# A change to a kernel

A Trainium2 kernel in raw Bass. Each change is traced through the code before it is run; then its result is given, and at the end why.

## The inputs

From the reference program:

~~~python
D_MODEL = 1024
BATCH = 1
SEQ = 512
DEPTH = 1
GLA_HEADS = 4
GLA_DK = D_MODEL // 2
GLA_DV = D_MODEL
GLA_GATE_RANK = 16
GLA_TAU = 16.0
GLA_CHUNK = 64
DSA_HEADS = 8
DSA_HEAD_DIM = 128
DSA_LATENT = 256
IDX_HEADS = 8
IDX_DIM = 64
DSA_TOPK = 256
Q_BLOCK = 128
PEER_HEADS = 8
PEER_NKEYS = 128
PEER_NEXPERTS = PEER_NKEYS * PEER_NKEYS
PEER_DKEY = 256
PEER_TOPK = 16
PEER_TOKEN_BLOCK = 128
NORM_EPS = 1e-6
IN_SIZES = (GLA_DK, GLA_DK, GLA_DV, GLA_DV, GLA_GATE_RANK,
            DSA_HEADS * DSA_HEAD_DIM, DSA_LATENT, IDX_HEADS * IDX_DIM, IDX_DIM, IDX_HEADS,
            D_MODEL, D_MODEL)
IN_TOTAL = sum(IN_SIZES)
DEPTH_2 = 2
N_MIXERS = 2
EXPAND = 2
D_INNER = EXPAND * D_MODEL
POOL_WINDOWS = (2, 4, 8, 16)
N_POOL_GROUPS = len(POOL_WINDOWS)
POOL_GROUP_DIM = D_INNER // N_POOL_GROUPS
SB_HEADS = 16
SB_QK_DIM = 64
SB_V_DIM = D_INNER // SB_HEADS
SB_QK_WIDTH = SB_HEADS * SB_QK_DIM
RMS_EPS = 1e-6
N_POOL_LAYERS = (DEPTH_2 + 1) // 2
N_SB_LAYERS = DEPTH_2 // 2
def setup_inputs(seed=0):
    out = dict(first_inputs(seed))
    for name, value in second_inputs(seed + 1).items():
        if name != "x":
            out[name + "_2"] = value
    return out
def setup_inputs(seed=0):
    import zlib
    import numpy as np
    out = dict(_drawn_inputs(seed))
    spreads = {}
    factors = {'gla_b_gate': 7.435,
     'gla_norm_g': 4.142,
     'dsa_kv_norm_g': 3.523,
     'norm_g_2': 3.241,
     'pool_scale_2': 5.688,
     'norm_f_2': 2.718}
    for name, (base, spread) in spreads.items():
        noise = np.random.default_rng([zlib.crc32(name.encode()), seed]).standard_normal(out[name].shape)
        drawn = base * np.exp(spread * noise) if base else spread * noise
        out[name] = __import__('jax').numpy.asarray(drawn.astype(out[name].dtype))
    for name, factor in factors.items():
        out[name] = (out[name] * factor).astype(out[name].dtype)
    return out
~~~

## The kernel

This version passes the check below. Parts that the changes do not touch are left out, as marked.

~~~python
import concourse.bass as bass
from concourse import mybir
P = 128
F32 = mybir.dt.float32
F32R = mybir.dt.float32r
BF16 = mybir.dt.bfloat16
U32 = mybir.dt.uint32
I32 = mybir.dt.int32
ACT = mybir.ActivationFunctionType
ALU = mybir.AluOpType
AX = mybir.AxisListType
S = 512
TT = S // P
D = 1024
KT = D // P
EPS = 1e-6
GH, GDK, GDV, CH = 4, 128, 256, 64
TAU = 16.0
DH, LAT, IH, IDD, TOPK = 8, 256, 8, 64, 128
PH, NK, PK = 8, 128, 16
ET = 8
NCHUNK = NK // ET
UH = 6
VEC_PARTS = (("b_ada", 48), ("norm1_g", 8), ("norm2_g", 8), ("final_norm_g", 8), ("gla_b_gate", 4),
             ("gla_norm_g", 8), ("dsa_kv_norm_g", 2), ("norm_g0", 8), ("norm_g1", 8), ("norm_f", 8),
             ("pool_scale", 16))
TG = 32
WINDOWS = (2, 4, 8, 16)
SBH = 16
NEG = -1e30
TAKEN = -3e38
NADA = 6 * KT
W_L1, W_G, W_ZA, W_A, W_ZB, W_B, W_O = 0, 24, 40, 48, 56, 64, 72
W_Q = 80
W_U = W_Q + PH * (2 + UH)
W_TAB = W_U + 8
W_V = W_Q + 2 * PH + NK
W_POOL = W_V + NK
W_SB = W_POOL + 64
W_END = W_SB + 64
RAW, SPLIT = 4, 2
NCONST = 20
NSMALL = 16 * 3
NSEL = 75
SEL_SHIFTED = 63
SB_REGIONS = [[(0, 0, 128), (512, 128, 384)], [(128, 128, 128), (1024, 256, 256)],
              [(256, 256, 128), (896, 384, 128)], [(384, 384, 128)]]
class Steps:
    def __init__(self, sem, *names):
        self.sem, self.names = sem, names
    def at(self, turn, name):
        return len(self.names) * turn + self.names.index(name) + 1
def lin_halves(first, count):
    return [("lin", w, part) for w in range(first, first + count) for part in range(2)]
def schedule_gla():
    main = []
    for h in range(GH):
        fill = lin_halves(W_G + 4 * h, 4)
        main += [("prep", h), *fill[0:3], ("attn", h), fill[3], ("kv", h, 0), ("kv", h, 1), fill[4], ("kv", h, 2),
                 fill[5], ("kv", h, 3), fill[6], ("o", h), fill[7], ("ms", h)]
    side = [("mask", 0)]
    for tt in range(1, TT):
        side += [("idx", tt, h) for h in range(IH)] + [("fill", tt)]
        side += [("top", tt, r) for r in range(TOPK // 8)] + [("mask", tt)]
    share = [2 if item[0] == "idx" else 1 for item in side]
    out, done = [("ckv",)], 0
    for n, item in enumerate(main):
        out.append(item)
        while done < len(side) and sum(share[:done + 1]) * len(main) <= sum(share) * (n + 1):
            out.append(side[done])
            done += 1
    return out
def schedule_dsa():
    fill = lin_halves(W_ZA, 2 * KT)
    out = [("ga", n) for n in range(KT)] + fill[:2] + [("qlat", 0)]
    done = 2
    for i in range(DH * TT + 1):
        if i < DH * TT:
            out.append(("score", i))
        if i % TT == TT - 1 and i // TT + 1 < DH:
            out.append(("qlat", i // TT + 1))
        if done < len(fill):
            out.append(fill[done])
            done += 1
        if i >= 1:
            out.append(("pt", i - 1))
            if i % TT == 0:
                out += [("out", i // TT - 1), ("oval", i // TT - 1)]
    return out
def build(nc, io):
    base = 16512
    def sb(name, shape, dt, kb):
        return nc.alloc_sbuf_tensor_at(name, shape, dt, offset=base + int(kb * 1024))
    xT = sb("xT", [P, KT, S], F32, 0)
    ah = sb("ah", [P, KT, S], F32R, 16)
    al = sb("al", [P, KT, S], F32R, 32)
    raw = [sb(f"raw{i}", [P, D], F32, 48 + 4 * i) for i in range(RAW)]
    wh = [sb(f"wh{i}", [P, D], F32R, 64 + 4 * i) for i in range(SPLIT)]
    wl = [sb(f"wl{i}", [P, D], F32R, 72 + 4 * i) for i in range(SPLIT)]
    cpos = [80.0]
    def const(name, shape, dt=F32):
        n = 1
        for d in shape[1:]:
            n *= d
        size = n * (2 if dt == BF16 else 4)
        t = sb(name, shape, dt, cpos[0])
        cpos[0] += (size + 31) // 32 * 32 / 1024
        return t
    ident = const("ident", [P, P])
    ones = const("ones", [P, P])
# ... lines 111 to 164 left out
    bh = sb("bh", [P, KT, S], F32R, 137)
    bl = sb("bl", [P, KT, S], F32R, 153)
    qlat = sb("qlat", [P, 2, S], F32, 169)
# ... lines 168 to 203 left out
    ch = sb("ch", [P, KT, S], F32R, 89)
    cl = sb("cl", [P, KT, S], F32R, 105)
    dh = sb("dh", [P, KT, S], F32R, 121)
    dl = sb("dl", [P, KT, S], F32R, 137)
# ... lines 208 to 213 left out
    SW = 1280
# ... lines 215 to 224 left out
    psum = nc.alloc_psum_tensor("psum", [P, 8, S], F32)
# ... lines 226 to 229 left out
    gate_table = nc.dram_tensor("gate_table", (S // TG, P, NK * TG), F32, kind="Internal").ap()
    act_table = nc.dram_tensor("act_table", (NK, P, S), F32, kind="Internal").ap()
    sem = nc.alloc_semaphore
# ... lines 233 to 239 left out
    tile_done = sem("tile_done")
    evacuated = sem("evacuated")
# ... lines 242 to 251 left out
    GP = Steps(sem("gla_pe"), "gate", "attn", "ket", "kv0", "kv1", "kv2", "kv3", "o", "ms")
    GA = Steps(sem("gla_act"), "abs", "exp", "ln", "eb", "enb", "ekd", "ket", "sq0", "sq1", "lnms", "rstd")
    GD = Steps(sem("gla_dve"), "min", "logalpha", "cumsum", "dif", "qd", "ki", "ke", "attn",
               *[f"s{c}" for c in range(1, 8)], "og0", "og1", "y0", "y1")
    CP = Steps(sem("ckv_pe"), "ms", "iw", "ckvn")
    CA = Steps(sem("ckv_act"), "sq0", "sq1", "ln", "rstd", "n0", "n1")
    CD = Steps(sem("ckv_dve"), "c0", "c1", "iw")
    idx_mm, idx_relu, idx_acc = sem("idx_mm"), sem("idx_relu"), sem("idx_acc")
    top_step = sem("top_step")
    ga_hi, ga_lo = sem("ga_hi"), sem("ga_lo")
    uk_here = [sem("uk_here0"), sem("uk_here1")]
    DP_q, DP_s, DP_t, DP_o, DP_v = sem("qlat_mm"), sem("logit_mm"), sem("probT_mm"), sem("olat_mm"), sem("oval_mm")
    DA_q, DA_e, DA_n, DA_o, DA_v = sem("qlat_out"), sem("prob_exp"), sem("prob_norm"), sem("olat_out"), sem("oval_out")
    DD = Steps(sem("dsa_dve"), "bias", "logit", "max", "inv")
    pT_out = sem("probT_out")
    y_step, y_hi, y_lo = sem("y_step"), sem("y_hi"), sem("y_lo")
    db_hi, db_lo = sem("dsaout_hi"), sem("dsaout_lo")
    pq_out, ps_mm = sem("pq_out"), sem("ps_mm")
    sel = sem("sel_step")
    sel_exp = sem("sel_exp")
    sT_mm, sT_step = sem("slotT_mm"), sem("slotT_step")
    HOT = Steps(sem("hot_step"), "key1", "key2", "gates")
    table_mm, table_out = sem("table_mm"), sem("table_out")
    table_stored = [sem("table_stored0"), sem("table_stored1")]
    act_stored = [sem(f"act_stored{j}") for j in range(4)]
    chunk_here = [sem("chunk_here0"), sem("chunk_here1")]
    e_mul, e_hi, e_lo = sem("e_mul"), sem("e_hi"), sem("e_lo")
    pl_step, pl_hi, pl_lo = sem("pool_step"), sem("pool_hi"), sem("pool_lo")
    pw_y, pw_hi, pw_lo = sem("pooly"), sem("pooly_hi"), sem("pooly_lo")
    SB = {name: sem("sb_" + name) for name in ("qk", "cum", "o",
                                               "abs", "exp", "ln", "hi", "a", "yhi", "zabs", "zexp", "zln", "zsig",
                                               "lb", "lo", "mask", "losplit", "sum", "amask", "zlog", "silu", "y", "ylo")}
    def groups(eng, count, body):
        if count == 1:
            body(0)
        else:
            with eng.Fori(0, count) as g:
                body(g)
    def item_of(table, index):
        return table[bass.ds(index, 1), :, :].rearrange("a p n -> p (a n)")
    PL_END, n = [], 0
    for half in range(2):
        for t in range(8):
            n += 2 * half + t // 4 + 1 + 3
            PL_END.append(n)
    SEQ_G, SEQ_D = schedule_gla(), schedule_dsa()
    block_cm = nc.Block()
    block = block_cm.__enter__()
    lin_segments = [("w_in", 0, W_L1, W_A), ("w_branch_a", 0, W_A, W_ZB), ("w_in", W_A, W_ZB, W_B),
                    ("w_branch_b", 0, W_B, W_O), ("w_out", 0, W_O, W_Q)]
    @block.sync
    def _(sp):
        def load(table, first, count, w, width=D):
            def four(g):
                for j in range(RAW):
                    sp.wait_ge(weights_split, w + 4 * g + j - RAW + 1)
                    sp.dma_start(raw[j][:, 0:width], item_of(table, first + 4 * g + j)).then_inc(raw_here[j], 16)
            groups(sp, count // RAW, four)
        sp.dma_start(cb[:, :], io["c"].broadcast_to([P, D])).then_inc(c_here, 16)
        for i in range(4):
            sp.dma_start(ada_first[:, i, :, :], io["w_ada"][4 * i:4 * i + 4].rearrange("t p n -> p t n"))\
                .then_inc(ada_first_here[i], 16)
        for j in range(RAW):
            sp.dma_start(raw[j][:, :], item_of(io["w_in"], j)).then_inc(raw_here[j], 16)
        load(io["w_in"], RAW, W_A - RAW, RAW)
        for name, first, w, end in lin_segments[1:]:
            load(io[name], first, end - w, w)
        with sp.Fori(0, PH) as h:
            for t in range(2 + UH):
                table, at = (io["peer_w_q"], 2 * h + t) if t < 2 else (io["peer_u"], UH * h + t - 2)
                sp.wait_ge(weights_split, W_Q + (2 + UH) * h + t - RAW + 1)
                sp.dma_start(raw[t % RAW][:, :], item_of(table, at)).then_inc(raw_here[t % RAW], 16)
        load(io["peer_u"], PH * UH, NK - PH * UH, W_U)
        load(io["peer_v"], 0, NK, W_V)
        for half in range(2):
            w = W_POOL + 32 * half
            load(io["pool_w_in"], 16 * half, 16, w)
            load(io["pool_w"], 8 * half, 8, w + 16, width=D // 2)
            load(io["pool_w_out"], 8 * half, 8, w + 24)
        for half in range(2):
            w = W_SB + 32 * half
            load(io["sb_w_in"], 24 * half, 24, w)
            load(io["sb_w_out"], 8 * half, 8, w + 24)
    @block.gpsimd
    def _(pool):
        steps = [
            pool.memset(ident[:, :], 0.0), pool.memset(ones[:, :], 1.0), pool.memset(strict[:, :], 1.0),
            pool.memset(block_causal[:, :], 1.0), pool.memset(neg[:, :], NEG),
            pool.memset(chunk_start[:, :], 1.0), pool.memset(zero[:, :], 0.0), pool.memset(eps[:, :], EPS),
            pool.memset(one[:, :], 1.0),
            pool.iota(iota_row[:, :], pattern=[[1, P]], base=0, channel_multiplier=0,
                      allow_small_or_imprecise_dtypes=True),
            pool.iota(iota16[:, :], pattern=[[1, PK]], base=0, channel_multiplier=0,
                      allow_small_or_imprecise_dtypes=True),
            pool.iota(relpos[:, :], pattern=[[1, 896]], base=-384, channel_multiplier=-1,
                      allow_small_or_imprecise_dtypes=True),
        ]
        for ins in steps:
            ins.then_inc(const_pool, 1)
        n = len(steps)
        pool.wait_ge(const_pool, n)
        for ins in (
            pool.affine_select(out=ident[:, :], in_=ident[:, :], compare_op=ALU.not_equal, fill=1.0, base=0,
                               pattern=[[-1, P]], channel_multiplier=1),
            pool.affine_select(out=strict[:, :], in_=strict[:, :], compare_op=ALU.is_gt, fill=0.0, base=0,
                               pattern=[[1, P]], channel_multiplier=-1),
            pool.affine_select(out=block_causal[:, :], in_=block_causal[:, :], compare_op=ALU.is_ge, fill=0.0,
                               base=0, pattern=[[1, P]], channel_multiplier=-1),
            pool.memset(chunk_start[:, :].rearrange("p (c t) -> p c t", t=CH)[:, :, 0:1], 0.0),
        ):
            ins.then_inc(const_pool, 1)
        pool.wait_ge(const_pool, n + 4)
        pool.memset(block_causal[0:CH, CH:P], 0.0).then_inc(const_pool, 1)
        pool.tensor_tensor(trilr[:, :], ones[:, :], strict[:, :], ALU.subtract).then_inc(const_pool, 1)
        pool.wait_ge(const_pool, n + 6)
        pool.tensor_tensor(trilr[:, :], trilr[:, :].bitcast(F32), ident[:, :], ALU.subtract).then_inc(const_pool, 1)
        pool.tensor_tensor(onesr[:, :], ones[:, :], zero[:, 0:1].broadcast_to([P, P]), ALU.add)\
            .then_inc(const_pool, 1)
        assert n + 8 == NCONST
        def split(w, j, g, width, first=False):
            s = j % SPLIT
            pool.wait_ge(raw_here[j], 16 * (g + 1))
            if not first:
                pool.wait_ge(tile_done, w - SPLIT + 1)
            pool.tensor_tensor(wh[s][:, 0:width], raw[j][:, 0:width], zero[:, 0:1].broadcast_to([P, width]),
                               ALU.add).then_inc(split_step, 1)
            pool.wait_ge(split_step, w + 1)
            pool.tensor_tensor(wl[s][:, 0:width], raw[j][:, 0:width], wh[s][:, 0:width].bitcast(F32),
                               ALU.subtract).then_inc(weights_split, 1)
        for j in range(RAW):
            split(j, j, 0, D, first=j < SPLIT)
        for w, count, width in [(RAW, W_POOL + 16 - RAW, D), (W_POOL + 16, 8, D // 2), (W_POOL + 24, 24, D),
                                (W_POOL + 48, 8, D // 2), (W_POOL + 56, W_END - W_POOL - 56, D)]:
            with pool.Fori(0, count // RAW) as g:
                for j in range(RAW):
                    split(w + 4 * g + j, j, w // 4 + g, width)
    @block.tensor
    def _(pe):
        def products(out, whi, wlo, ahi, alo, start, stop):
            pe.matmul(out, whi, ahi, start=start, stop=False, skip_group_check=True)
            pe.matmul(out, whi, alo, start=False, stop=False, skip_group_check=True)
            return pe.matmul(out, wlo, ahi, start=False, stop=stop, skip_group_check=True)
        def lin(w, j, hi, lo, k0=0, kt=KT, free=True, part=None, ready=None):
            if part != 1:
                pe.wait_ge(weights_split, w + 1)
                if free:
                    pe.wait_ge(evacuated, w - 3)
            s = j % SPLIT
            ks = range(kt) if part is None else range(kt // 2 * part, kt // 2 * (part + 1))
            for k in ks:
                if ready is not None:
                    pe.wait_ge(ready[0], ready[1] + k + 1)
                cols = slice(P * k, P * k + P)
                mm = products(acc[j], wh[s][:, cols], wl[s][:, cols], hi[:, k0 + k, :], lo[:, k0 + k, :],
                              k == 0, k == kt - 1)
            if part != 0:
                mm.then_inc(tile_done, 1)
        def lin_start(w, hi, lo, sem, base, free=True):
            for j in range(4):
                lin(w + j, j, hi, lo, free=free, ready=(sem, base) if j == 0 else None)
        def lin_loop(w, count, hi, lo):
            def four(g):
                for j in range(4):
                    lin(w + 4 * g + j, j, hi, lo)
            groups(pe, count // 4, four)
        def lin_tokens(w, turns, hi, lo):
            def turn(g):
                for j in range(4):
                    pe.wait_ge(weights_split, w + 4 * g + j + 1)
                    if j == 0:
                        pe.wait_ge(evacuated, w + 4 * g)
# ... lines 423 to 437 left out
        def norm(o):
            for k in range(KT):
                pe.wait_ge(nsq_done, KT * o + k + 1)
                pe.matmul(aux[0], ones[:, :], nsq[:, k % 2, :], start=k == 0, stop=k == KT - 1)\
                    .then_inc(nmm_done, 1)
        pe.wait_ge(const_pool, NCONST)
        norm(0)
        lin_start(0, ah, al, nlo_done, 0, free=False)
# ... lines 446 to 449 left out
        for item in SEQ_G:
# ... lines 451 to 490 left out
            elif kind == "kv":
                h, t = item[1:]
                if t == 0:
                    pe.wait_ge(GA.sem, GA.at(h, "ket"))
                    pe.wait_ge(GD.sem, GD.at(h, "attn"))
                    if h:
                        pe.wait_ge(GA.sem, GA.at(h - 1, "rstd"))
# ... lines 498 to 525 left out
            elif kind == "idx":
# ... lines 527 to 530 left out
                else:
                    pe.wait_ge(evacuated, W_G)
                    pe.wait_ge(CD.sem, CD.at(0, "iw"))
                rows = slice(IDD * (h % 2), IDD * (h % 2) + IDD)
                pe.matmul(aux[3][:, 0:P * (tt + 1)], iq[rows, h // 2, P * tt:P * tt + P],
                          ik[rows, 0:P * (tt + 1)], start=True, stop=True).then_inc(idx_mm, 1)
        for item in SEQ_D:
# ... lines 538 to 546 left out
            elif kind == "qlat":
# ... lines 548 to 551 left out
                elif h == 0:
                    pe.wait_ge(GA.sem, GA.at(GH - 1, "rstd"))
                    pe.wait_ge(idx_relu, 3 * IH)
                    pe.wait_ge(evacuated, W_ZA)
                for c in range(2):
                    mm = pe.matmul(aux[2 + c], uk[:, h % 2, P * c:P * c + P], qk[:, h, :], start=True, stop=True)
# ... lines 558 to 580 left out
            elif kind == "out":
                h = item[1]
                pe.wait_ge(pT_out, TT * (h + 1))
                if h + 1 < DH:
                    pe.wait_ge(DA_q, h + 2)
                for c in range(2):
                    for b in range(TT):
                        mm = pe.matmul(aux[2 + c][:, P * b:S], ckvn[:, b, P * c:P * c + P], pT[:, b, P * b:S],
                                       start=b == 0, stop=b == TT - 1, skip_group_check=True)
                mm.then_inc(DP_o, 1)
            elif kind == "oval":
                h = item[1]
                pe.wait_ge(DA_o, h + 1)
                for c in range(2):
                    mm = pe.matmul(aux[2], uv[:, h % 2, c, :], olat[:, c, :], start=c == 0, stop=c == 1)
                mm.then_inc(DP_v, 1)
        lin_loop(W_ZB, 8, ah, al)
        pe.wait_ge(db_lo, KT)
        lin_loop(W_B, 8, bh, bl)
        lin_start(W_O, ah, al, y_lo, 0)
        lin_loop(W_O + 4, 4, ah, al)
        norm(1)
        for h in range(PH):
            w = W_Q + (2 + UH) * h
            for t in range(3):
                lin(w + t, t, ah, al, ready=(nlo_done, KT) if h == t == 0 else None)
            for side in range(2):
                pe.wait_ge(evacuated, w + side + 1)
                if h >= 2:
                    pe.wait_ge(sel, NSEL * (h - 2) + 24)
                for t in range(TT):
                    mm = pe.matmul(aux[2 * (h % 2) + side][:, P * t:P * t + P], pq[:, h % 2, side, P * t:P * t + P],
                                   keys[:, side, :], start=True, stop=True)
                mm.then_inc(ps_mm, 1)
            for t in range(3, 2 + UH):
                lin(w + t, t % 4, ah, al)
        lin_loop(W_U, 4, ah, al)
        pe.wait_ge(sel, NSEL * PH)
        for part in range(3):
            for t in range(TT):
                mm = pe.transpose(aux[part][:, P * t:P * t + P], slots[:, part, t, :], ident[:, :])
            mm.then_inc(sT_mm, 1)
        lin_loop(W_U + 4, 4, ah, al)
        pe.wait_ge(sT_step, 8)
        def table(g, first):
            for b in range(8):
                lin(W_TAB + 8 * g + b, b % 4, ah, al)
# ... lines 628 to 640 left out
        lin_loop(W_V - 8, 8, ah, al)
        def experts(g, first=False, last=False):
            for e in range(2 * ET):
                v = W_V + 2 * ET * g + e
# ... lines 645 to 649 left out
                for d in range(KT):
                    cols = slice(P * d, P * d + P)
                    mm = products(psum[:, (d + 4) % 8, :], wh[e % 2][:, cols], wl[e % 2][:, cols], eh[:, e % 4, :],
                                  el[:, e % 4, :], first and e == 0, last and e == 2 * ET - 1)
                mm.then_inc(tile_done, 1)
        experts(0, first=True)
        with pe.Fori(1, NCHUNK // 2 - 1) as g:
            experts(g)
        experts(NCHUNK // 2 - 1, last=True)
        norm(2)
        norm(3)
        for half in range(2):
            w = W_POOL + 32 * half
            lin_start(w, ah, al, nlo_done, 2 * KT)
            lin_loop(w + 4, 12, ah, al)
            for n in range(8):
                if n % 4 == 0:
                    pe.wait_ge(pl_lo, 8 * half + n + 4)
                lin(w + 16 + n, n % 4, ch, cl, k0=n // 4 * 4, kt=4)
            pe.wait_ge(pw_lo, 8 * half + 8)
            lin_loop(w + 24, 8, dh, dl)
        norm(4)
        def scores(i):
            hd = i % 8
            rows = slice(64 * (hd % 2), 64 * (hd % 2) + 64)
            q, k = sqk[rows, hd // 2, :], sqk[rows, 4 + hd // 2, :]
            if i:
                pe.wait_ge(SB["lo"], i)
            for b in range(TT):
                for at, c0, n in SB_REGIONS[b]:
                    mm = pe.matmul(aux3[:, at:at + n], k[:, P * b:P * b + P], q[:, c0:c0 + n],
                                   start=True, stop=True, skip_group_check=True)
            mm.then_inc(SB["qk"], 1)
        for half in range(2):
            w = W_SB + 32 * half
            lin_start(w, ah, al, nlo_done, 3 * KT)
            lin_loop(w + 4, 4, ah, al)
            pe.wait_ge(evacuated, w + 8)
            scores(8 * half)
            lin_tokens(w + 8, 2, ah, al)
            pe.wait_ge(evacuated, w + 16)
            for hd in range(8):
# ... lines 692 to 695 left out
                if i:
                    pe.wait_ge(SB["sum"], i)
                plan = [(trilr, b, b) for b in range(TT)] + [(onesr, b, c) for b in range(TT) for c in range(b + 1, TT)]
                sums = []
# ... lines 700 to 707 left out
                for n, (mat, src, to, m) in enumerate(sums):
                    mm = pe.matmul(acc3[:, to:to + m], mat[:, :], src, start=banks[n] not in banks[:n],
                                   stop=banks[n] not in banks[n + 1:], skip_group_check=True)
                mm.then_inc(SB["cum"], 1)
                pe.wait_ge(weights_split, w + 16 + hd + 1)
                pe.wait_ge(evacuated, w + 16 + hd)
                s = hd % SPLIT
                for kk in range(KT):
                    cols = slice(P * kk, P * kk + P)
                    mm = products(acc[0], wh[s][:, cols], wl[s][:, cols], ah[:, kk, :], al[:, kk, :],
                                  kk == 0, kk == KT - 1)
                mm.then_inc(tile_done, 1)
                pe.wait_ge(SB["amask"], i + 1)
                if i:
                    pe.wait_ge(SB["y"], i)
                for b in range(TT):
                    for at, c0, n in SB_REGIONS[b]:
                        mm = pe.matmul(aux[3][:, c0:c0 + n], sv[:, b, P * hd:P * hd + P], sa[:, at:at + n],
                                       start=at == 0, stop=b == TT - 1, skip_group_check=True)
                mm.then_inc(SB["o"], 1)
            pe.wait_ge(SB["ylo"], 8 * half + 8)
            lin_loop(w + 24, 8, ch, cl)
        norm(5)
    @block.scalar
    def _(act):
        def evac(w, j, dst, func=ACT.Copy, done=None, scale=1.0):
            act.wait_ge(tile_done, w + 1 if done is None else done)
            act.activation(dst, acc[j], func, scale=scale).then_inc(evacuated, 1)
        def evac_loop(w, count, dst, func=ACT.Copy, scale=1.0):
            def four(g):
                for j in range(4):
                    evac(w + 4 * g + j, j, dst[:, bass.ds(4 * g + j, 1), :].rearrange("p a n -> p (a n)"), func,
                         scale=scale)
            if count == 4:
                for j in range(4):
                    evac(w + j, j, dst[:, j, :], func, scale=scale)
            else:
                groups(act, count // 4, four)
        def evac_tokens(w, turns, dst):
            for g in range(turns):
                for j in range(4):
                    evac(w, j, dst[:, j, S * g:S * g + S], done=w + 4 * g + 4)
        def log_exp():
            act.preload_act_table_set("natural_log_exp_and_others")
        def inverse_root(log, out, total, count, log_done, turn, done):
            act.activation(log, total, ACT.Ln, scale=1.0 / count, bias=eps[:, :]).then_inc(log_done, 1)
            act.wait_ge(log_done, turn)
            act.activation(out, log, ACT.Exp, scale=-0.5).then_inc(done, 1)
        def norm(o, ready, base, split=None, shift=None, per=1):
            for k in range(KT):
                act.wait_ge(ready, base if ready is xin_here else base + per * (k + 1))
                if k >= 2 or o:
                    act.wait_ge(nmm_done, KT * o + k - 1)
                act.activation(nsq[:, k % 2, :], xT[:, k, :], ACT.Square).then_inc(nsq_done, 1)
            act.wait_ge(nmm_done, KT * o + KT)
            inverse_root(nlog[:, :], nrs[:, :], aux[0], D, nln_done, o + 1, ninv_done)
            if shift is not None:
                act.wait_ge(ada_done, split + 1)
            if split is not None:
                for k in range(KT):
                    act.wait_ge(nxn_done, KT * split + k + 1)
                    act.activation(ah[:, k, :], nxn[:, k % 2, :], ACT.Identity,
                                   bias=zero[:, 0:1] if shift is None else shift[:, k:k + 1]).then_inc(nhi_done, 1)
        act.dma_start(xT[:, :, :], io["x"]).then_inc(xin_here, 16)
        for dst, name in ((vec, "vec"), (gwu, "gla_w_gate_up"), (keys, "peer_sub_keys")):
# ... lines 773 to 782 left out
        for w, dst in enumerate(outs):
            evac(w, w % 4, dst, done=w // 4 * 4 + 4 if 12 <= w < 20 else None)
            if w < 16:
                act.wait_ge(ada_used, 16 + 2 * max(w - 2, 0))
# ... lines 787 to 789 left out
        for item in SEQ_G:
            kind = item[0]
            if kind == "ckv":
                act.wait_ge(evacuated, 4)
                for k in range(2):
                    act.activation(gt1[:, k, :], ckv[:, k, :], ACT.Square).then_inc(CA.sem, 1)
                act.wait_ge(CP.sem, CP.at(0, "ms"))
                inverse_root(nlog[:, :], nrs[:, :], aux[0], LAT, CA.sem, CA.at(0, "ln"), CA.sem)
                act.wait_ge(CP.sem, CP.at(0, "ckvn"))
                for b in range(2):
                    act.activation(ckvn[:, 2 * b:2 * b + 2, :].rearrange("p a n -> p (a n)"), psum[:, 5 + b, :],
                                   ACT.Copy).then_inc(CA.sem, 1)
            elif kind == "lin":
                w, part = item[1:]
                h, r = divmod(w - W_G, 4)
                if part == 0 or r == 0:
                    continue
                if r == 1:
                    for n in range(2):
                        evac(w - 1 + n, (w - 1 + n) % 4, gr[:, 2 * h + n, :], ACT.Silu)
                    log_exp()
                else:
                    act.wait_ge(GD.sem, GD.at(h, "ke"))
                    evac(w, w % 4, qk[:, 2 * h + r - 2, :])
            elif kind == "prep":
                h = item[1]
                act.wait_ge(GP.sem, GP.at(h, "gate"))
                if h:
                    act.wait_ge(GD.sem, GD.at(h - 1, "y1"))
                act.activation(gt1[:, 0, :], aux[0], ACT.Abs, bias=VEC["gla_b_gate"][:, h:h + 1])\
                    .then_inc(GA.sem, 1)
                act.wait_ge(GA.sem, GA.at(h, "abs"))
                act.activation(gt1[:, 0, :], gt1[:, 0, :], ACT.Exp, scale=-1.0).then_inc(GA.sem, 1)
                act.wait_ge(GA.sem, GA.at(h, "exp"))
                act.activation(gt1[:, 0, :], gt1[:, 0, :], ACT.Ln, bias=one[:, :]).then_inc(GA.sem, 1)
                act.wait_ge(GD.sem, GD.at(h, "cumsum"))
                act.activation(geb[:, :], gb[:, :], ACT.Exp, scale=1.0 / TAU).then_inc(GA.sem, 1)
                act.activation(gki[:, :], gb[:, :], ACT.Exp, scale=-1.0 / TAU).then_inc(GA.sem, 1)
                act.wait_ge(GD.sem, GD.at(h, "dif"))
                act.activation(gke[:, :], gke[:, :], ACT.Exp, scale=1.0 / TAU).then_inc(GA.sem, 1)
            elif kind == "attn":
                h = item[1]
                act.wait_ge(GP.sem, GP.at(h, "ket"))
# ... lines 833 to 838 left out
            elif kind == "ms":
                h = item[1]
                act.wait_ge(GP.sem, GP.at(h, "ms"))
                inverse_root(gki[:, :], gke[:, :], aux[2], GDV, GA.sem, GA.at(h, "lnms"), GA.sem)
            elif kind == "idx":
# ... lines 844 to 848 left out
                    act.wait_ge(idx_acc, i - 1)
                act.activation(rel[:, i % 2, 0:n], aux[3][:, 0:n], ACT.Relu, scale=IDD ** -0.5).then_inc(idx_relu, 1)
        def load_head(h):
            act.dma_start(uk[:, h % 2, :], io["dsa_w_uk"][h]).then_inc(uk_here[h % 2], 16)
            act.dma_start(uv[:, h % 2, :, :], io["dsa_w_uv"][h]).then_inc(uk_here[h % 2], 16)
        act.wait_ge(GD.sem, GD.at(GH - 1, "y1"))
        load_head(0)
        load_head(1)
        for item in SEQ_D:
            kind = item[0]
            if kind == "ga":
                n = item[1]
                act.activation(bh[:, n, :], gr[:, n, :], ACT.Copy).then_inc(ga_hi, 1)
            elif kind == "lin":
                w, part = item[1:]
                if w < W_A and part and w % 2:
                    act.wait_ge(ga_lo, w - W_ZA + 1)
                    for n in (w - 1, w):
                        evac(n, n % 4, gr[:, n - W_ZA, :], ACT.Sigmoid)
                    log_exp()
            elif kind == "qlat":
                h = item[1]
                act.wait_ge(DP_q, h + 1)
                for c in range(2):
                    ins = act.activation(qlat[:, c, :], aux[2 + c], ACT.Copy)
                ins.then_inc(DA_q, 1)
            elif kind == "score":
                i = item[1]
                n = P * (i % TT + 1)
                act.wait_ge(DD.sem, DD.at(i, "max"))
                act.activation(prob[:, i % 2, 0:n], prob[:, i % 2, 0:n], ACT.Exp, bias=rowstat[:, 0, i:i + 1],
# ... lines 880 to 897 left out
        for n in range(KT):
            act.activation(bh[:, n, :], qk[:, n, :], ACT.Copy).then_inc(db_hi, 1)
        evac_loop(W_ZB, 8, zb, ACT.Sigmoid)
        for n in range(KT):
# ... lines 902 to 904 left out
        norm(1, evacuated, W_O, split=1, shift=shift2)
        def gelu(w, bank, u, j, turn, first=False):
            if not first:
                act.wait_ge(act_stored[j], 16 * turn)
            evac(w, bank, act_out[:, j, :], ACT.Gelu)
            act.wait_ge(evacuated, w + 1)
            act.dma_start(item_of(act_table, u), act_out[:, j, :]).then_inc(act_stored[j], 16)
        for h in range(PH):
            for side in range(2):
# ... lines 914 to 916 left out
                if h >= 2:
                    act.wait_ge(ps_mm, 2 * (h - 2) + side + 1)
                evac(w, w % 4, pq[:, h % 2, side, :])
            for t in range(UH):
# ... lines 921 to 927 left out
        U_TAB = PH * UH + 8
        def load_acts(half, c):
            act.dma_start(act_in[:, half, :, :], act_table[bass.ds(ET * c, ET)].rearrange("e p n -> p e n"))\
                .then_inc(chunk_here[half], 16)
        def load_gates(half, c):
            act.dma_start(gt[:, half, :, :],
                          gate_table.rearrange("g p (c n) -> c p g n", c=NCHUNK)[bass.ds(c, 1)]
                          .rearrange("a p g n -> p (a g) n")).then_inc(chunk_here[half], 16)
# ... lines 936 to 939 left out
        load_acts(1, 1)
        def table(g, first):
            for b in range(8):
                gelu(W_TAB + 8 * g + b, b % 4, U_TAB + 8 * g + b, b % 4, U_TAB // 4 + 2 * g + b // 4)
# ... lines 944 to 957 left out
        for u in range(NK - 8, NK):
# ... lines 959 to 963 left out
            gelu(W_V - NK + u, u % 4, u, u % 4, u // 4)
        def experts(g, first=False, last=False):
            for half in range(2):
                for e in range(ET * half, ET * half + ET):
# ... lines 968 to 977 left out
        experts(0, first=True)
# ... lines 979 to 982 left out
        norm(2, evacuated, W_V, per=NK // KT)
        norm(3, nout_done, 0, split=2)
        for half in range(2):
            w = W_POOL + 32 * half
            act.wait_ge(evacuated, w)
            for n in range(8):
# ... lines 989 to 993 left out
                act.wait_ge(pl_step, PL_END[i])
                act.activation(ch[:, n, :], um[:, n % 2, :], ACT.Copy).then_inc(pl_hi, 1)
            evac_loop(w + 8, 8, zs, ACT.Silu)
            for n in range(8):
                act.wait_ge(evacuated, w + 17 + n)
                act.activation(dh[:, n, :], um[:, n % 2, :], ACT.Copy).then_inc(pw_hi, 1)
        log_exp()
        norm(4, evacuated, W_SB - 8, split=3)
        def y_high(i):
            act.wait_ge(SB["y"], i + 1)
            act.activation(ch[:, i % 8, :], sy[:, :], ACT.Copy).then_inc(SB["yhi"], 1)
        for half in range(2):
            w = W_SB + 32 * half
# ... lines 1007 to 1009 left out
            for hd in range(-1, 8):
# ... lines 1011 to 1025 left out
                if hd >= 0:
                    act.wait_ge(SB["sum"], i + 1)
                    if i:
                        act.wait_ge(SB["o"], i)
# ... lines 1030 to 1053 left out
    def _(dve):
        def tt(out, a, b, op):
            return dve.tensor_tensor(out, a, b, op)
        def stt(out, a, s, b, op0, op1):
            return dve.scalar_tensor_tensor(out=out, in0=a, scalar=s, in1=b, op0=op0, op1=op1)
        def norm(o, gain, split=None, shift=None, dst=None, out=0):
            dve.wait_ge(ninv_done, o + 1)
            for k in range(KT + 1):
                if split is None:
                    if k < KT:
                        stt(dst[:, k, :], xT[:, k, :], gain[:, k:k + 1], nrs[:, :], ALU.mult, ALU.mult)\
                            .then_inc(nout_done, 1)
                    continue
                if k < KT:
                    if k >= 2:
                        dve.wait_ge(nlo_done, KT * split + k - 1)
                    stt(nxn[:, k % 2, :], xT[:, k, :], gain[:, k:k + 1], nrs[:, :], ALU.mult, ALU.mult)\
                        .then_inc(nxn_done, 1)
                if k:
                    dve.wait_ge(nhi_done, KT * split + k)
                    stt(al[:, k - 1, :], nxn[:, (k - 1) % 2, :], zero[:, 0:1] if shift is None else shift[:, k - 1:k],
                        ah[:, k - 1, :].bitcast(F32), ALU.add, ALU.subtract).then_inc(nlo_done, 1)
        dve.wait_ge(csil_done, 1)
        def modulate(tile, n):
            dve.tensor_tensor_reduce(out=tile, in0=tile, in1=cb[:, :], scale=1.0, scalar=0.0, op0=ALU.mult,
                                     op1=ALU.add, accum_out=ada_sum[:, n:n + 1]).then_inc(ada_used, 1)
        def modulation(a, z, turn):
            dve.wait_ge(ada_used, z)
            tt(ada[:, a:z], ada_sum[:, a:z], VEC["b_ada"][:, a:z], ALU.add).then_inc(ada_done, 1)
            dve.wait_ge(ada_done, turn)
# ... lines 1084 to 1106 left out
        def chain(ins):
            top[0] += 1
            ins.then_inc(top_step, 1)
            dve.wait_ge(top_step, top[0])
        for item in SEQ_G:
            kind = item[0]
            if kind == "ckv":
# ... lines 1114 to 1118 left out
                dve.tensor_scalar(iwn[:, :, :], aux[3].rearrange("p (t n) -> p t n", t=TT)[:, :, 32:32 + IH],
                                  IH ** -0.5, None, ALU.mult).then_inc(CD.sem, 1)
                dve.wait_ge(CD.sem, CD.at(0, "c1"))
                dve.memset(gat[:, :, :], 0.0).then_inc(const_vec, 1)
                dve.wait_ge(const_vec, 7)
                dve.wait_ge(evacuated, W_G)
            elif kind == "prep":
                h = item[1]
# ... lines 1127 to 1145 left out
            elif kind == "attn":
                h = item[1]
                dve.wait_ge(GP.sem, GP.at(h, "attn"))
                dve.copy_predicated(gat[:, :, :], block_causal[:, :].bitcast(U32).unsqueeze(1).broadcast_to([P, TT, P]),
                                    aux[1].rearrange("p (t n) -> p t n", t=TT)).then_inc(GD.sem, 1)
            elif kind == "kv":
                h, t = item[1:]
                dve.wait_ge(GP.sem, GP.at(h, f"kv{t}"))
                for c in range(2 * t, min(2 * t + 2, 7)):
                    new = aux[2 - c % 2][:, 0:GDV]
# ... lines 1156 to 1161 left out
            elif kind == "ms":
                h = item[1]
                dve.wait_ge(GA.sem, GA.at(h, "rstd"))
                dve.wait_ge(evacuated, W_G + 4 * h + 2)
                for v in range(2):
                    stt(gt1[:, v, :], aux[1 - v], VEC["gla_norm_g"][:, 2 * h + v:2 * h + v + 1], gke[:, :],
# ... lines 1168 to 1192 left out
            elif kind == "mask":
                t = item[1]
                n = P * (t + 1)
                if t == 0:
                    chain(dve.memset(maskneg[:, 0, 0:P], 0.0))
                else:
                    chain(dve.tensor_scalar(maskneg[:, t, 0:n], score[:, 0:n], -1e38, NEG, ALU.is_ge, ALU.mult))
                chain(dve.copy_predicated(maskneg[:, t, P * t:P * t + P], strict[:, :].bitcast(U32), neg[:, :]))
        for item in SEQ_D:
            kind = item[0]
            if kind == "ga":
                n = item[1]
                dve.wait_ge(ga_hi, n + 1)
                tt(bl[:, n, :], gr[:, n, :], bh[:, n, :].bitcast(F32), ALU.subtract).then_inc(ga_lo, 1)
            elif kind == "lin":
                w, part = item[1:]
                if w >= W_A and part:
                    n = w - W_A
                    if n == 0:
                        dve.wait_ge(evacuated, W_A)
                    dve.wait_ge(tile_done, w + 1)
                    tt(gr[:, n, :], acc[w % 4], gr[:, n, :], ALU.mult).then_inc(evacuated, 1)
            elif kind == "score":
                i = item[1]
                h, t = divmod(i, TT)
                n = P * (t + 1)
                if i:
                    dve.wait_ge(DD.sem, DD.at(i - 1, "logit"))
                stt(tneg[:, 0:n], relpos[:, 384 - P * t:384 - P * t + n], 2.0 ** -(h + 1), maskneg[:, t, 0:n],
                    ALU.mult, ALU.add).then_inc(DD.sem, 1)
                dve.wait_ge(DD.sem, DD.at(i, "bias"))
                dve.wait_ge(DP_s, i + 1)
# ... lines 1225 to 1241 left out
        for n in range(KT):
            dve.wait_ge(db_hi, n + 1)
            tt(bl[:, n, :], qk[:, n, :], bh[:, n, :].bitcast(F32), ALU.subtract).then_inc(db_lo, 1)
        dve.wait_ge(evacuated, W_B)
        for n in range(KT + 1):
            if n < KT:
# ... lines 1248 to 1260 left out
        for h in range(PH):
            n = [NSEL * h]
            def step(ins):
                n[0] += 1
                return ins.then_inc(sel, 1)
            def settle():
                dve.wait_ge(sel, n[0])
            pairs = [(side, t) for side in range(2) for t in range(TT)]
            scores = [psum[:, 4 + 2 * (h % 2) + side, :] for side in range(2)]
            dve.wait_ge(ps_mm, 2 * h + 2)
            for side, t in pairs:
                step(dve.max(topv[:, side, t, 0:8], scores[side][:, P * t:P * t + P]))
# ... lines 1273 to 1331 left out
        for part in range(2):
            dve.wait_ge(sT_mm, part + 1)
            dve.tensor_copy(slotT[:, part, :], aux[part]).then_inc(sT_step, 1)
        dve.wait_ge(sT_mm, 3)
        dve.tensor_copy(gpart[:, 0, :], aux[2]).then_inc(sT_step, 1)
        for part in range(2):
            dve.wait_ge(sT_step, 3 + 2 * part)
            dve.tensor_copy(gp16[:, part, :], gpart[:, part, :]).then_inc(sT_step, 1)
            dve.wait_ge(sT_step, 4 + 2 * part)
            tt(gpart[:, part + 1, :], gpart[:, part, :], gp16[:, part, :], ALU.subtract).then_inc(sT_step, 1)
        dve.wait_ge(sT_step, 7)
        dve.tensor_copy(gp16[:, 2, :], gpart[:, 2, :]).then_inc(sT_step, 1)
        dve.wait_ge(sT_step, 8)
        def one_hots(g, first):
            iota8 = iota_row[:, :].unsqueeze(1).broadcast_to([P, 8, P])
            for b in range(8):
# ... lines 1348 to 1388 left out
        for half in range(2):
            w = W_POOL + 32 * half
            for n in range(8):
# ... lines 1392 to 1411 left out
                dve.wait_ge(pl_hi, i + 1)
                tt(cl[:, n, :], m, ch[:, n, :].bitcast(F32), ALU.subtract).then_inc(pl_lo, 1)
            dve.wait_ge(evacuated, w + 16)
            for n in range(8):
                m = um[:, n % 2, :]
                dve.wait_ge(tile_done, w + 17 + n)
                stt(m, acc[n % 4], VEC["pool_scale"][:, 8 * half + n:8 * half + n + 1], zs[:, n, :], ALU.mult, ALU.mult)\
                    .then_inc(evacuated, 1)
                dve.wait_ge(pw_hi, 8 * half + n + 1)
                tt(dl[:, n, :], m, dh[:, n, :].bitcast(F32), ALU.subtract).then_inc(pw_lo, 1)
            for n in range(8):
                dve.wait_ge(tile_done, w + 25 + n)
                tt(xT[:, n, :], acc[n % 4], xT[:, n, :], ALU.add).then_inc(evacuated, 1)
        norm(4, VEC["norm_g1"], split=3)
        def y_low(i):
            dve.wait_ge(SB["yhi"], i + 1)
            tt(cl[:, i % 8, :], sy[:, :], ch[:, i % 8, :].bitcast(F32), ALU.subtract).then_inc(SB["ylo"], 1)
        diag = strict[:, :].unsqueeze(1).broadcast_to([P, TT, P])
        for half in range(2):
            w = W_SB + 32 * half
            for hd in range(-1, 8):
                i = 8 * half + hd
                n = i + 1
                if hd >= 0:
                    dve.wait_ge(SB["cum"], i + 1)
                    tt(slb[i % 2][:, :], acc3, slb[i % 2][:, :], ALU.add).then_inc(SB["sum"], 1)
                if hd < 7:
                    dve.wait_ge(SB["ln"], n + 1)
# ... lines 1440 to 1459 left out
                if hd >= 0:
# ... lines 1461 to 1466 left out
                    if i:
                        dve.wait_ge(SB["ylo"], i)
                    tt(sy[:, :], aux[3], zs[:, 1, :], ALU.mult).then_inc(SB["y"], 1)
            y_low(8 * half + 7)
# ... lines 1471 to 1475 left out
def _tiles(w):
    k, n = w.shape[0] // 128, w.shape[1] // 128
    return w.reshape(k, 128, n, 128).transpose(2, 1, 0, 3).reshape(n, 128, k * 128)
def _token_tiles(w):
    n = w.shape[1] // 512
    return w.reshape(4, 2, 128, n, 512).transpose(3, 0, 2, 1, 4).reshape(4 * n, 128, 1024)
def _columns(v):
    return v.reshape(-1, 128).T
# ... lines 1484 to 1531 left out
def kernel(**inputs):
# ... lines 1533 to 1537 left out
    for name, a in _layout({k: _np.asarray(v) for k, v in inputs.items()}).items():
        a = _np.ascontiguousarray(a)
        arrays[f"in_{name}"] = a
        io[name] = nc.dram_tensor(f"in_{name}", a.shape, mybir.dt.from_np(a.dtype), kind="ExternalInput").ap()
    io["out"] = nc.dram_tensor("out", (128, 8, 512), F32, kind="ExternalOutput").ap()
# ... lines 1543 to 1547 left out
~~~

## The check

Each version is built for the chip and then run in the instruction-level simulator with its race detector on. The run must end, and the outputs must be finite and agree with the reference within bounds. A version can fail by a data race, a semaphore race, a deadlock, NaN or inf, wrong values, a read of memory that it has not written, or a refusal by the build. The simulator fills memory that was never written with NaN and refuses most reads of bytes that still belong to an earlier tile. The race detector takes semaphore waits and drains, with what follows from them, as order. Queue order serves between TensorE's matmuls and transposes, except in the row-tile case below; on another engine it does not order a compute instruction's write after an earlier compute instruction's read, whatever the distance. It also counts as data races, when nothing orders them, two engines on one PSUM bank and 32-partition quadrant, reads included; two matmuls from different row tiles of one tiling mode into one bank and quadrant; and two Pool instructions in which different Q7 cores both read or both write the same 16 partitions, the cores being counted from each operand's start partition. A wait on an engine's compute instruction covers its earlier compute instructions. Most reads of SBUF or PSUM bytes last written under another tensor's name are refused, padding included.

## Change 1, to the kernel above

~~~diff
--- before.py
+++ after.py
@@ -39,6 +39,7 @@
 W_SB = W_POOL + 64
 W_END = W_SB + 64
 RAW, SPLIT = 4, 2
+PARTS = 4
 NCONST = 20
 NSMALL = 16 * 3
 NSEL = 75
@@ -50,14 +51,15 @@
         self.sem, self.names = sem, names
     def at(self, turn, name):
         return len(self.names) * turn + self.names.index(name) + 1
-def lin_halves(first, count):
-    return [("lin", w, part) for w in range(first, first + count) for part in range(2)]
+def lin_parts(first, count):
+    return [("lin", w, part) for w in range(first, first + count) for part in range(PARTS)]
 def schedule_gla():
     main = []
     for h in range(GH):
-        fill = lin_halves(W_G + 4 * h, 4)
-        main += [("prep", h), *fill[0:3], ("attn", h), fill[3], ("kv", h, 0), ("kv", h, 1), fill[4], ("kv", h, 2),
-                 fill[5], ("kv", h, 3), fill[6], ("o", h), fill[7], ("ms", h)]
+        fill = iter(lin_parts(W_G + 4 * h, 4))
+        for item, parts in ((("prep", h), 5), (("attn", h), 2), (("kv", h, 0), 1), (("kv", h, 1), 1), (("kv", h, 2), 1),
+                            (("kv", h, 3), 1), (("o", h), 2), (("ms", h), 3)):
+            main += [item] + [next(fill) for _ in range(parts)]
     side = [("mask", 0)]
     for tt in range(1, TT):
         side += [("idx", tt, h) for h in range(IH)] + [("fill", tt)]
@@ -71,22 +73,24 @@
             done += 1
     return out
 def schedule_dsa():
-    fill = lin_halves(W_ZA, 2 * KT)
-    out = [("ga", n) for n in range(KT)] + fill[:2] + [("qlat", 0)]
-    done = 2
+    fill = lin_parts(W_ZA, 2 * KT)
+    out = [("ga", n) for n in range(KT)] + fill[:PARTS] + [("qlat", 0)]
+    fill = fill[PARTS:]
     for i in range(DH * TT + 1):
         if i < DH * TT:
             out.append(("score", i))
         if i % TT == TT - 1 and i // TT + 1 < DH:
             out.append(("qlat", i // TT + 1))
-        if done < len(fill):
-            out.append(fill[done])
-            done += 1
+        out += fill[:1]
         if i >= 1:
             out.append(("pt", i - 1))
-            if i % TT == 0:
-                out += [("out", i // TT - 1), ("oval", i // TT - 1)]
-    return out
+        if i >= 1 and i % TT == 0:
+            out.append(("out", i // TT - 1))
+        out += fill[1:2]
+        fill = fill[2:]
+        if i >= 1 and i % TT == 0:
+            out.append(("oval", i // TT - 1))
+    return out + fill
 def build(nc, io):
     base = 16512
     def sb(name, shape, dt, kb):
@@ -266,7 +270,7 @@
     pT_out = sem("probT_out")
     y_step, y_hi, y_lo = sem("y_step"), sem("y_hi"), sem("y_lo")
     db_hi, db_lo = sem("dsaout_hi"), sem("dsaout_lo")
-    pq_out, ps_mm = sem("pq_out"), sem("ps_mm")
+    ps_mm = sem("ps_mm")
     sel = sem("sel_step")
     sel_exp = sem("sel_exp")
     sT_mm, sT_step = sem("slotT_mm"), sem("slotT_step")
@@ -277,7 +281,7 @@
     chunk_here = [sem("chunk_here0"), sem("chunk_here1")]
     e_mul, e_hi, e_lo = sem("e_mul"), sem("e_hi"), sem("e_lo")
     pl_step, pl_hi, pl_lo = sem("pool_step"), sem("pool_hi"), sem("pool_lo")
-    pw_y, pw_hi, pw_lo = sem("pooly"), sem("pooly_hi"), sem("pooly_lo")
+    pw_hi, pw_lo = sem("pooly_hi"), sem("pooly_lo")
     SB = {name: sem("sb_" + name) for name in ("qk", "cum", "o",
                                                "abs", "exp", "ln", "hi", "a", "yhi", "zabs", "zexp", "zln", "zsig",
                                                "lb", "lo", "mask", "losplit", "sum", "amask", "zlog", "silu", "y", "ylo")}
@@ -392,19 +396,19 @@
             pe.matmul(out, whi, alo, start=False, stop=False, skip_group_check=True)
             return pe.matmul(out, wlo, ahi, start=False, stop=stop, skip_group_check=True)
         def lin(w, j, hi, lo, k0=0, kt=KT, free=True, part=None, ready=None):
-            if part != 1:
+            if not part:
                 pe.wait_ge(weights_split, w + 1)
                 if free:
                     pe.wait_ge(evacuated, w - 3)
             s = j % SPLIT
-            ks = range(kt) if part is None else range(kt // 2 * part, kt // 2 * (part + 1))
+            ks = range(kt) if part is None else range(kt // PARTS * part, kt // PARTS * (part + 1))
             for k in ks:
                 if ready is not None:
                     pe.wait_ge(ready[0], ready[1] + k + 1)
                 cols = slice(P * k, P * k + P)
                 mm = products(acc[j], wh[s][:, cols], wl[s][:, cols], hi[:, k0 + k, :], lo[:, k0 + k, :],
                               k == 0, k == kt - 1)
-            if part != 0:
+            if part in (None, PARTS - 1):
                 mm.then_inc(tile_done, 1)
         def lin_start(w, hi, lo, sem, base, free=True):
             for j in range(4):
@@ -595,8 +599,8 @@
                     mm = pe.matmul(aux[2], uv[:, h % 2, c, :], olat[:, c, :], start=c == 0, stop=c == 1)
                 mm.then_inc(DP_v, 1)
         lin_loop(W_ZB, 8, ah, al)
-        pe.wait_ge(db_lo, KT)
-        lin_loop(W_B, 8, bh, bl)
+        lin_start(W_B, bh, bl, db_lo, 0)
+        lin_loop(W_B + 4, 4, bh, bl)
         lin_start(W_O, ah, al, y_lo, 0)
         lin_loop(W_O + 4, 4, ah, al)
         norm(1)
@@ -666,8 +670,8 @@
                 if n % 4 == 0:
                     pe.wait_ge(pl_lo, 8 * half + n + 4)
                 lin(w + 16 + n, n % 4, ch, cl, k0=n // 4 * 4, kt=4)
-            pe.wait_ge(pw_lo, 8 * half + 8)
-            lin_loop(w + 24, 8, dh, dl)
+            lin_start(w + 24, dh, dl, pw_lo, 8 * half)
+            lin_loop(w + 28, 4, dh, dl)
         norm(4)
         def scores(i):
             hd = i % 8
@@ -725,8 +729,8 @@
                         mm = pe.matmul(aux[3][:, c0:c0 + n], sv[:, b, P * hd:P * hd + P], sa[:, at:at + n],
                                        start=at == 0, stop=b == TT - 1, skip_group_check=True)
                 mm.then_inc(SB["o"], 1)
-            pe.wait_ge(SB["ylo"], 8 * half + 8)
-            lin_loop(w + 24, 8, ch, cl)
+            lin_start(w + 24, ch, cl, SB["ylo"], 8 * half)
+            lin_loop(w + 28, 4, ch, cl)
         norm(5)
     @block.scalar
     def _(act):
@@ -802,13 +806,13 @@
             elif kind == "lin":
                 w, part = item[1:]
                 h, r = divmod(w - W_G, 4)
-                if part == 0 or r == 0:
+                if part < PARTS - 1:
                     continue
                 if r == 1:
                     for n in range(2):
                         evac(w - 1 + n, (w - 1 + n) % 4, gr[:, 2 * h + n, :], ACT.Silu)
                     log_exp()
-                else:
+                elif r > 1:
                     act.wait_ge(GD.sem, GD.at(h, "ke"))
                     evac(w, w % 4, qk[:, 2 * h + r - 2, :])
             elif kind == "prep":
@@ -861,7 +865,7 @@
                 act.activation(bh[:, n, :], gr[:, n, :], ACT.Copy).then_inc(ga_hi, 1)
             elif kind == "lin":
                 w, part = item[1:]
-                if w < W_A and part and w % 2:
+                if w < W_A and part == PARTS - 1 and w % 2:
                     act.wait_ge(ga_lo, w - W_ZA + 1)
                     for n in (w - 1, w):
                         evac(n, n % 4, gr[:, n - W_ZA, :], ACT.Sigmoid)
@@ -1206,7 +1210,7 @@
                 tt(bl[:, n, :], gr[:, n, :], bh[:, n, :].bitcast(F32), ALU.subtract).then_inc(ga_lo, 1)
             elif kind == "lin":
                 w, part = item[1:]
-                if w >= W_A and part:
+                if w >= W_A and part == PARTS - 1:
                     n = w - W_A
                     if n == 0:
                         dve.wait_ge(evacuated, W_A)
~~~

### Trace

1. The diff, in order.
- `PARTS = 4` is added.
- `lin_halves` becomes `lin_parts`, and `schedule_gla` distributes sixteen parts per head.
- `schedule_dsa` emits up to two parts per turn, one of them between `out` and `oval`.
- The semaphores `pq_out` and `pw_y` go.
- `lin` runs `kt // PARTS` k-tiles per part. It waits on part 0 or None and increments `tile_done` on the last part or None.
- Three full waits, on `db_lo`, `pw_lo` and `SB["ylo"]`, become `lin_start` with one wait per k, followed by `lin_loop` of 4. These touch banks `acc[0..3]`, with operands `bh/bl`, `dh/dl` and `ch/cl`.
- The scalar and vector `lin` items now act on `part == PARTS - 1`.

2. GLA part count: 5+2+1+1+1+1+2+3 = 16 = 4 tiles × 4 parts, so `next(fill)` never runs out. Head h, tiles r0..r3: `prep` is followed by r0 p0-3 and r1 p0; `attn` by r1 p1-2; `kv0` by r1 p3; `kv1`, `kv2` and `kv3` by r2 p0, p1 and p2; `o` by r2 p3 and r3 p0; `ms` by r3 p1-3. Each part covers 2 k-tiles (8 // 4), so p3 ends at k = 7 with `stop`. The start flag at k == 0 falls in p0 only. In `lin`, `if not part` is true for None and for 0, which matches the old meaning of the wait.

3. Can the later evacuations block GLA? ACT evacuates r0 and r1 at r1 p3. DVE `ms` waits `evacuated, W_G + 4 * h + 2`, and that item follows r1 p3 on every engine. Tile r3 is evacuated after ACT's `ms`. Its bank is next used by r3 of the following head, whose `wait_ge(evacuated, w - 3)` asks for exactly that tile. ACT `ms` needs PE `ms`, and PE r3 p0 before it waits only for tile r3 of head h-1. No cycle appears in the printed items. Writes into `qk` keep `GD.at(h, "ke")`. The `elif r > 1` leaves r == 0 without a branch, as intended.

4. DSA: 64 parts, 4 of them before `qlat 0`, 60 left. Two per turn uses turns 0 to 29 of 33. Even turns take p0 and p1; odd turns take p2 before `pt` and p3 after it. Tile 41 ends at turn 1, tile 48 starts at turn 14, and tile 55 ends at turn 29. The part between `out` and `oval` falls on a turn divisible by 4, so it is p1 and brings no evacuation. Tile 48 needs tile 44 evacuated; that happens with tile 45 at turn 9. The order holds.

5. `evacuated` changes hands from DVE to ACT at 56. Could ACT increment before DVE's last one? ACT's score items of turns 30 and 31 wait on `DD` steps that DVE issues after tile 55's evacuation, and a wait covers DVE's earlier instructions. Closed by `act.wait_ge(DD.sem, DD.at(i, "max"))`.

6. `lin_start(W_B, bh, bl, db_lo, 0)`: tile 64 reads `bh[:, k]` and `bl[:, k]` after `db_lo >= k + 1`. DVE's `db_lo` step waits `db_hi`, so both halves of the pair are ready. Bank 0 held tile 60, and the wait is `evacuated >= 61`, which covers it. Tiles 65 to 67 follow j = 0, which has already waited for 8.

7. `lin_start(w + 24, dh, dl, pw_lo, 8 * half)`: bank 0 last held tile w+20, because the pool tiles use `n % 4`. The wait `evacuated >= w + 21` covers that tile. At k = 7 the wait is `pw_lo >= 8 * half + 8`. DVE's `pw_lo` of n follows its own evacuation of n, so banks 1 to 3 are free before j = 1. This hunk holds.

8. `lin_start(w + 24, ch, cl, SB["ylo"], 8 * half)`: is the bank rotation the same here? It is not. In the head loop every gate tile w+16+hd goes to bank 0: `mm = products(acc[0], ...)`, guarded by `pe.wait_ge(evacuated, w + 16 + hd)`. So bank 0 last holds tile w+23, and its evacuation is `evacuated >= w + 24`. `lin(w + 24, 0, ...)` waits only `evacuated >= w + 21`, met through tile w+20. With half = 0, w = 216: the last gate tile is 239, its evacuation makes 240, and the new wait asks 237. At hd = 7 PE has already waited for 239, so this wait adds nothing.

9. Does another wait close it? Formerly `pe.wait_ge(SB["ylo"], 8 * half + 8)` stood in front. The last `ylo` follows the last `y`, which multiplies by `zs[:, 1, :]`, the gate made from bank 0. Now k = 0 needs only `ylo >= 8 * half + 1`, the low part of head 0, which is long past. PE's nearest waits are `amask >= i + 1` and `y >= i`; for i = 7 that is `amask >= 8` and `y >= 7`, which is head 6's `y`. Neither names head 7's gate.

10. Could `amask` of head 7 cover the readers of bank 0? The vector and scalar lines for the gate are left out in part (1030 to 1053, 1461 to 1466). The semaphore list names `"sum", "amask", "zlog", "silu", "y", "ylo"` in that order, with `zabs`, `zexp`, `zln`, `zsig` after `a`. That reads as a gate chain issued after the mask. `amask` needs the attention weights, not the gate tile, so nothing printed makes it wait for tile w+23. The gate matmuls (24 of N = 512) also come after `cum`, so the gate chain naturally runs late.

11. Consequence at hd = 7: after the `o` matmuls PE issues the k = 0 product with `start=True` into bank 0, while ACT or DVE may still read tile w+23 there. The Trainium skill's PSUM page states that TensorE writing and ScalarE or VectorE reading the same bank and quadrant together is a collision. The access is unordered whatever the timing. Banks 1 to 3 (`acc3`, read by `sum`) are touched only from j = 1, after k = 7 has waited for all of `ylo`; they are safe.

12. Remaining places: `pq_out` and `pw_y` have no printed use. Removing the names frees semaphores only. No buffer grows.

13. Weighing: the schedules, counts and the first two `lin_start` hunks hold. The third drops the only printed wait that ordered the last gate tile's readers before bank 0 is rewritten. The doubt is whether unseen lines read that tile before `amask`; the semaphore names suggest the opposite. The forecast is a data race on PSUM bank 0, in the first half of the stick-breaking layer.

Verdict before the run: it fails with a data race (chance of passing: 20 in 100).

### Result

The version failed with a data race.

~~~text
PsumBankConflict: PSUM bank conflict (core 0): Activation READ(psum) and the earlier PE WRITE(psum) both use PSUM bank 0, partitions 0-31, and nothing orders them: the earlier instruction is PE instruction #12831 and engine Activation is only synchronized with PE instructions through #12819.
Prior Instruction I-10468 :  PE Matmult out=[dt.float32@psum_set:[[4096, 128], [1, 512]]] in=[dt.float32r@cl_149_set+512:[[4096, 128], [1, 512]], dt.float32r@wh0_56_set+128:[[1024, 128], [1, 128]]] start_tensor_calc=False stop_tensor_calc=False tile_size=(128, 128) tile_position=(0, 0) 
Current Instruction I-14070 : ACT Activation wait:S[tile_done]>=440 out=[dt.float32@zs_152_set:[[4096, 128], [1, 512]]] in=[dt.float32@psum_set:[[4096, 128], [1, 512]], 0, 1, 0] func=ActivationFunctionType.Copy  update:S[evacuated]++1
~~~

## Trying a fix

Steps 8 and 11 found it. With `w` = 416, not step 8's 216, `tile_done` 440 marks Activation's copy of tile 439 out of bank 0; PE #12831 is tile 440's k = 1 product from `cl`. PE must first wait for `evacuated` 440.

~~~diff
--- before.py
+++ after.py
@@ -730,4 +730,5 @@
                                        start=at == 0, stop=b == TT - 1, skip_group_check=True)
                 mm.then_inc(SB["o"], 1)
+            pe.wait_ge(evacuated, w + 24)
             lin_start(w + 24, ch, cl, SB["ylo"], 8 * half)
             lin_loop(w + 28, 4, ch, cl)
~~~

The copy of tile w+23 brings `evacuated` to w+24: 440 in the first half, 472 in the second. PE has already issued that gate tile and the head's `o` matmuls, so the wait should not deadlock. The per-k `ylo` waits stay. In the other two `lin_start` hunks the banks rotate, so `w - 3` names the right tile. The remaining risk is a reader of bank 0 in the left-out lines. Chance of passing: 91 in 100.

The patched version passed the check.

The run confirms that one wait for `evacuated` of `w + 24` clears the report, and no other fault followed; the patched version was not run on a chip. The patch cures the fault in both halves and keeps the per-k waits. It removes the overlap of tile `w + 24`'s first products with the copy of the last gate tile, which was the fault itself. The printed lines show no other place to mend. The other hunks passed together, so none is proven alone.

## Why change 1 failed

The deciding rule is the check's bank and quadrant rule: two engines on one PSUM bank and 32-partition quadrant need an order. The Trainium skill's PSUM page backs it. Before the change, the full wait on `SB["ylo"]` gave that order: head 7's low part follows its `y`, which reads `zs[:, 1, :]`, presumably made from the copied gate through left-out lines. On a chip the kernel could end with a collision error or with wrong values; it was not run there.

The trace in hindsight. Steps 8 and 9 decided it: bank 0 last holds the gate tile, and neither remaining wait covers its evacuation.

Step 8 is false in its numbers: "w = 216: the last gate tile is 239, its evacuation makes 240, and the new wait asks 237". W_SB is 416, so these are 439, 440 and 437, and the earlier PE wait at hd = 7 is for 439. The relation is unaffected.

Step 10 rested on semaphore names for left-out lines; the result settles its doubt: ACT's evacuation of the gate is not ordered before PE's write. Step 11's "ACT or DVE" is settled as ACT. Its clearing of banks 1 to 3 rests on the unprinted `acc3`; the patched version passed without a further wait for them.

To carry over. When one full wait before a matmul loop is split into a wait per k-tile, list every PSUM access the full wait covered through its chain, and check that some wait that remains still orders each one before the loop's first write to its bank. The loop's own `evacuated` count does so only if it covers the last tile held in that bank, which it may not after a loop that put every tile in one bank.
